# A change to a kernel

A Trainium2 kernel in raw Bass. Each change is traced through the code before it is run; then its result is given, and at the end why.

## The inputs

From the reference program:

~~~python
D_MODEL = 1024
BATCH = 1
SEQ = 256
DEPTH = 2
N_A_LAYERS = (DEPTH + 1) // 2
N_B_LAYERS = DEPTH // 2
N_DENSE = (DEPTH + 1) // 2
N_MOE = DEPTH // 2
MLA_HEADS = 8
QK_NOPE = 128
QK_ROPE = 64
V_HEAD = 128
Q_LORA = 384
KV_LORA = 256
ROPE_THETA = 10000.0
Q_BLOCK = 128
SWA_HEADS = 16
SWA_KV_HEADS = 2
SWA_HEAD_DIM = 64
WINDOW = 128
BLOCK = 128
REL_BUCKETS = 32
REL_MAX_DIST = 128
D_FF = 2816
N_EXPERTS = 8
TOP_K = 2
D_FF_EXPERT = 3584
EPS = 1e-6
NEG_INF = -1e30
kernel_name = "yoco_mla_swa_sink_t5_moe_trunk"
_drawn_inputs = setup_inputs
def setup_inputs(seed: int = 0) -> dict:
    key = jax.random.key(seed)
    ks = iter(jax.random.split(key, 40))
    f32 = jnp.float32
    def w(shape, fan_in):
        return jax.random.normal(next(ks), shape, f32) * (fan_in ** -0.5)
    def gain(shape):
        return 1.0 + 0.1 * jax.random.normal(next(ks), shape, f32)
    def small(shape, s=0.02):
        return s * jax.random.normal(next(ks), shape, f32)
    x = jax.random.normal(next(ks), (BATCH, SEQ, D_MODEL), f32)
    offset = jax.random.randint(next(ks), (BATCH, 1), 0, 1024, dtype=jnp.int32)
    positions = (offset + jnp.arange(SEQ, dtype=jnp.int32)[None, :]).astype(jnp.int32)
    kvw = SWA_KV_HEADS * SWA_HEAD_DIM
    return {
        "x": x,
        "positions": positions,
        "mla_w_in": w((N_A_LAYERS, D_MODEL, Q_LORA + KV_LORA + QK_ROPE), D_MODEL),
        "mla_g_q": gain((N_A_LAYERS, Q_LORA)),
        "mla_g_kv": gain((N_A_LAYERS, KV_LORA)),
        "mla_w_uq": w((N_A_LAYERS, Q_LORA, MLA_HEADS * (QK_NOPE + QK_ROPE)), Q_LORA),
        "mla_w_ukv": w((N_A_LAYERS, KV_LORA, MLA_HEADS * (QK_NOPE + V_HEAD)), KV_LORA),
        "mla_w_o": w((N_A_LAYERS, MLA_HEADS * V_HEAD, D_MODEL), MLA_HEADS * V_HEAD),
        "kv_g": gain((D_MODEL,)),
        "kv_w": w((D_MODEL, 2 * kvw), D_MODEL),
        "kv_b": small((2 * kvw,)),
        "swa_w_q": w((N_B_LAYERS, D_MODEL, SWA_HEADS * SWA_HEAD_DIM), D_MODEL),
        "swa_b_q": small((N_B_LAYERS, SWA_HEADS * SWA_HEAD_DIM)),
        "swa_sinks": small((N_B_LAYERS, SWA_HEADS), 0.5),
        "swa_w_o": w((N_B_LAYERS, SWA_HEADS * SWA_HEAD_DIM, D_MODEL), SWA_HEADS * SWA_HEAD_DIM),
        "swa_b_o": small((N_B_LAYERS, D_MODEL)),
        "rel_bias": small((REL_BUCKETS, SWA_HEADS), 0.5),
        "g_attn": gain((DEPTH, D_MODEL)),
        "g_ffn": gain((DEPTH, D_MODEL)),
        "ffn_w_gate": w((N_DENSE, D_MODEL, D_FF), D_MODEL),
        "ffn_w_up": w((N_DENSE, D_MODEL, D_FF), D_MODEL),
        "ffn_w_down": w((N_DENSE, D_FF, D_MODEL), D_FF),
        "moe_w_router": w((N_MOE, D_MODEL, N_EXPERTS), D_MODEL),
        "moe_w_gate": w((N_MOE, N_EXPERTS, D_MODEL, D_FF_EXPERT), D_MODEL),
        "moe_w_up": w((N_MOE, N_EXPERTS, D_MODEL, D_FF_EXPERT), D_MODEL),
        "moe_w_down": w((N_MOE, N_EXPERTS, D_FF_EXPERT, D_MODEL), D_FF_EXPERT),
        "g_final": gain((D_MODEL,)),
    }
def setup_inputs(seed=0):
    import zlib
    import numpy as np
    out = dict(_drawn_inputs(seed))
    spreads = {}
    factors = {'swa_b_q': 5.837, 'swa_sinks': 7.107}
    for name, (base, spread) in spreads.items():
        noise = np.random.default_rng([zlib.crc32(name.encode()), seed]).standard_normal(out[name].shape)
        drawn = base * np.exp(spread * noise) if base else spread * noise
        out[name] = __import__('jax').numpy.asarray(drawn.astype(out[name].dtype))
    for name, factor in factors.items():
        out[name] = (out[name] * factor).astype(out[name].dtype)
    return out
~~~

## The kernel

This version passes the check below. Parts that the changes do not touch are left out, as marked.

~~~python
from contextlib import ExitStack
import numpy as np
import concourse.bass as bass
from concourse import mybir
ALU = mybir.AluOpType
ACT = mybir.ActivationFunctionType
AX = mybir.AxisListType
F32 = mybir.dt.float32
F32R = mybir.dt.float32r
BF16 = mybir.dt.bfloat16
I32 = mybir.dt.int32
U32 = mybir.dt.uint32
P = 128
D = 1024
KD = D // P
S = 256
TT = S // P
EPS = 1e-6
# ... lines 19 to 31 left out
NE, DFE = 8, 3584
HALF_F = DFE // 2
CH = HALF_F // 4
TILES = HALF_F // P
Q = 32
SLOTS = 96
NARROW = 64
REST = SLOTS - NARROW
SWEEPS = -(-S // SLOTS)
ITEMS_MAX = NE * SWEEPS
# ... lines 42 to 48 left out
THIRDS = SLOTS // Q
LOOP_HEAD_AT = 144
C_ID, C_TRI, C_ONE, C_MLA, C_WIN, C_IOTA = 0, 128, 256, 384, 768, 1024
C_E8 = C_IOTA + SLOTS
# ... lines 53 to 57 left out
C_N = C_NEXT + SLOTS
# ... lines 59 to 66 left out
def constants():
# ... lines 68 to 77 left out
    c[:, C_IOTA:C_IOTA + SLOTS] = np.arange(SLOTS)
# ... lines 79 to 84 left out
    c[:, C_NEXT:C_NEXT + SLOTS] = np.arange(SLOTS) + 1
# ... lines 86 to 89 left out
class Semaphores:
    def __init__(self, sem):
# ... lines 92 to 114 left out
        self.rstd_ready = sem("rstd_ready")
        self.half_squares = sem("half_squares")
        self.eps_added = sem("eps_added")
        self.xn_ready = sem("xn_ready")
        self.xn_ready_a = sem("xn_ready_a")
        self.h_final = sem("h_final")
        self.gained_last = sem("gained_last")
        self.row_done = sem("row_done")
# ... lines 123 to 216 left out
        self.y_ready_a = sem("y_ready_a")
        self.y_ready_v = sem("y_ready_v")
# ... lines 219 to 227 left out
        self.sgt_ready = sem("sgt_ready")
        self.scat_mm = sem("scat_mm")
        self.h_added = sem("h_added")
def build(nc, x, positions, w_in, g_q, g_kv, w_uq, w_ukv, w_o, kv_g, kv_w, kv_b, swa_w_q, swa_b_q,
          swa_sinks, swa_w_o, swa_b_o, rel_bias, g_attn, g_ffn, f_gate, f_up, f_down, w_router,
          e_gate, e_up, e_down, g_final, consts, out):
    with ExitStack() as ctx:
# ... lines 235 to 241 left out
        ps = ctx.enter_context(nc.psum_tensor("ps", [P, 8, 512], F32))
# ... lines 243 to 245 left out
        h = sb("h", [P, TT, D])
        xn = sb("xn", [P, TT, D])
        xT = sb("xT", [P, KD, S])
# ... lines 249 to 255 left out
        stat = sb("stat", [P, 16])
# ... lines 257 to 269 left out
        ident = cst[:, C_ID:C_ID + P]
# ... lines 271 to 294 left out
        kT = xn[:].rearrange("p t n -> p (t n)").rearrange("p (k n) -> p k n", k=MH)
        v_rows = xT[:].rearrange("p k n -> p (k n)").rearrange("p (t n) -> p t n", t=TT)
# ... lines 297 to 305 left out
        xT_hi = over("xT_hi", [P, KD, S], "xT", 0)
# ... lines 307 to 314 left out
        bias1 = carve(AH * S, "p (k n) -> p k n", k=AH)
        onehot = sb("onehot", [P, 2, 3, P], BF16)
        assert used[0] <= 12288
        posq_i = sb("posq_i", [P, S], I32)
        posq = sb("posq", [P, S])
        posk_i = sb("posk_i", [P, 96], I32)
        posk = sb("posk", [P, 96])
        tabs_h = sb("tabs_h", [P, 2, 64])
        tabs = sb("tabs", [P, 64])
# ... lines 324 to 329 stand in the diff
        Q_BANK = (0, 5, 5, 5)
        SCORE_BANK, SOUT_BANK = (2, 3, 4, 7), 6
        def head_at(n):
            return 4 * (n // 4) + (0, 2, 1, 3)[n % 4]
        sqT = carve(G * S, "p (k n) -> p k n", k=G)
        skT = carve(S)
        sv = carve(TT * P, "p (t n) -> p t n", t=TT)
        spT = carve(4 * 3 * P, "p (k n) -> p k n", k=4)
        assert used[0] <= BIAS0
# ... lines 339 to 341 left out
        bo_row = xn[:, 0, :]
        used[0] = 0
        sel = carve(TT * SLOTS, "p (t n) -> p t n", t=TT)
        selg = carve(TT * SLOTS, "p (t n) -> p t n", t=TT)
        sgt = carve(TT * P, "p (t n) -> p t n", t=TT)
        xgT = carve(KD * SLOTS, "p (k n) -> p k n", k=KD)
        at_ysb = used[0]
        ysb = carve(D)
# ... lines 350 to 353 left out
        hhT = carve(2 * TILES * SLOTS, "p (a j n) -> p a j n", a=2, j=TILES)
# ... lines 355 to 357 left out
        gfin = xT2[:].rearrange("p k n -> p (k n)")[:, 0:D]
        assert at["xT2"] == at["xT"] + 4 * KD * S
        early_row = over("early_row", [P, PIECE], "xT", 0, F32)
# ... lines 361 to 390 left out
        units.append(("d", FCH - 1, 0, f_cols(FCH - 1) // P, D))
# ... lines 392 to 412 left out
        def ffn_piece(kind, c):
            name, n, last = "f%s%d" % (kind, c), f_cols(c), units_of(kind, c)[-1]
            if kind == "d":
                return (name, fd[:, 4 * c:4 * c + n // P, :], n // P, D, s.wlo_ready, last + 1)
            sem, count = (s.fgu_mm, 2) if name == "fg0" else (s.wlo_ready, last + 1)
# ... lines 418 to 423 left out
        stream += [
            ("kvw", kvw, KD, 256, s.sv_mm, 2),
            ("wq0", swq[:, 0:4, :], 4, D, s.sq_mm, 4),
            ("wq1", swq[:, 4:8, :], 4, D, s.sq_mm, 4),
# ... lines 428 to 452 left out
        pieces += [("d", half, part) for half in range(2) for part in range(TILES * D // PIECE)]
# ... lines 454 to 466 left out
        def piece_here(eng, i, m, first):
            if first and m in AHEAD_A:
                eng.wait_ge(s.ahead_loaded_a, 16 * len(AHEAD_A))
            elif first and m in AHEAD_B:
                eng.wait_ge(s.ahead_loaded_b, 16)
            elif first and m in AHEAD_C:
# ... lines 473 to 479 left out
        def down_row(r):
            c0 = (place(DOWN0, False) + D * r) % (LAPS * PIECE)
            return whole[:, c0:c0 + D]
        def down_pieces(r):
            return range(DOWN0 + D * r // PIECE, DOWN0 + (D * r + D - 1) // PIECE + 1)
        def last_down_row(m):
            return (PIECE * (m + 1 - DOWN0) - 1) // D
        def in_tail(r):
            return D * r + D > PIECE * (NP - DOWN0) - PIECE // 2
# ... lines 489 to 513 left out
        def _(sp):
            sp.dma_start(h[:, 0, :], x[0, 0:P, :]).then_inc(s.x_loaded0, 16)
            sp.dma_start(ident, consts[:, C_ID:C_ID + P]).then_inc(s.ident_loaded, 16)
            sp.dma_start(h[:, 1, :], x[0, P:2 * P, :]).then_inc(s.x_loaded1, 16)
            for n, (name, src, k, cols, _, _) in enumerate(stream):
                old = earlier_fill(n, slot_of[n])
                if old is not None:
                    sp.wait_ge(stream[old][4], stream[old][5])
                sp.dma_start(w_of(name), src).then_inc(slot_landed[slot_of[n]], 16)
                if name == "win_q":
                    sp.dma_start(cst[:, C_ID + P:C_N], consts[:, C_ID + P:C_N]).then_inc(s.consts_loaded, 16)
# ... lines 525 to 529 left out
            def room_for(i, m, first):
                if first and turn_of(m, True) < LAPS:
                    for sl in dense_under(m):
                        if sl >= 5:
                            sp.wait_ge(*used_up(NU - 1))
                        else:
                            sp.wait_ge(*stream[earlier_fill(DENSE, sl)][4:6])
                    return
                if not first and m < LAPS:
                    sp.wait_ge(s.down_mm, i * (2 * TILES) + (last_down_row(m + 2 * LAPS) + 2 - 2 * TILES))
# ... lines 540 to 545 left out
                if k < KD - 1:
                    sp.wait_ge(s.gu_read, i * (2 * KD - 2) + ((KD - 1) * (kind == "u") + k + 1))
                else:
                    sp.wait_ge(s.gate_mm if kind == "g" else s.up_mm, i * (2 * THIRDS) + 2 * THIRDS)
            def load_item(i, expert, first):
                for m in range(NP):
                    if first and m == 5:
                        sp.wait_ge(s.spT_mm, AH)
                        for ma, room in AHEAD_A.items():
                            sp.dma_start(room, piece_of_expert(ma, expert)).then_inc(s.ahead_loaded_a, 16)
                        sp.wait_ge(s.spv_mm, MH)
                        for ma, room in AHEAD_B.items():
                            sp.dma_start(room, piece_of_expert(ma, expert)).then_inc(s.ahead_loaded_b, 16)
                    if first and m == LAPS + 1:
                        sp.wait_ge(s.swo_mm, 4)
                        sp.wait_ge(s.router_mm, 2)
                        for ma, room in AHEAD_C.items():
                            sp.dma_start(room, piece_of_expert(ma, expert)).then_inc(s.ahead_loaded_c, 16)
# ... lines 564 to 566 left out
                    if m < NP - 1:
                        sp.dma_start(piece(m, first), piece_of_expert(m, expert)).then_inc(landing(m, first), 16)
                    else:
                        src, mid = piece_of_expert(m, expert), PIECE // 2
                        sp.dma_start(piece(m, first)[:, 0:mid], src[:, 0:mid]).then_inc(landing(m, first), 16)
                        sp.dma_start(piece(m, first)[:, mid:PIECE], src[:, mid:PIECE]).then_inc(s.tail_landed, 16)
            load_item(0, 0, True)
            sp.wait_ge(s.counts_ready, 1)
            sp.wait_ge(s.order_ready, 1)
            with sp.Fori(1, NE) as i:
                load_item(i, sp.value_load(order[0:1, bass.ds(i, 1)], min_val=0, max_val=NE - 1), False)
            items = sp.value_load(n_items[0:1, 0:1], min_val=NE, max_val=ITEMS_MAX)
            for sweep in range(1, SWEEPS):
                with sp.If(items > sweep * NE):
                    with sp.Fori(0, NE) as e:
                        load_item(e + sweep * NE, sp.value_load(order[0:1, bass.ds(e, 1)], min_val=0, max_val=NE - 1), False)
# ... lines 583 to 591 stand in the diff
        def _(pool):
            more = [
                (posq_i[:], positions[0:1, :].to_broadcast([P, S])),
                (kvb_row[:], kv_b[P:2 * P].rearrange("(a n) -> a n", a=1)),
                (wr[:, 0:KD, :], w_router[0].rearrange("(k p) e -> p k e", p=P)),
                (sinks_h[:], swa_sinks[0:1, :].to_broadcast([P, AH])),
            ]
            for kk in range(4):
                more.append((posk_i[32 * kk:32 * kk + 32, 0:64], positions[0:1, 64 * kk:64 * kk + 64].to_broadcast([32, 64])))
                more.append((posk_i[32 * kk:32 * kk + 32, 64:96], positions[0:1, 32 * kk:32 * kk + 32].to_broadcast([32, 32])))
            done = [0]
            def rstd(dst, src, n=1):
                done[0] += 1
                pool.wait_ge(s.ms_ready, done[0])
                nc.gpsimd.tensor_tensor(stat[:, dst:dst + n], stat[:, src:src + n], minus_half[:, 0:n], ALU.pow).then_inc(s.rstd_ready, 1)
            def rstd_rows():
                for t in range(TT):
                    rstd(4 + t, 2 + t)
            def rstd_of_halves(n, t):
                pool.wait_ge(s.half_squares, 4 * n + 2 * t + 1)
                nc.gpsimd.tensor_scalar(stat[:, 10 + t:11 + t], stat[:, 6 + t:7 + t], EPS, None, ALU.add).then_inc(s.eps_added, 1)
                rstd(4 + t, 2 + t)
            nc.gpsimd.memset(minus_half[:], -0.5).then_inc(s.pool_chain, 1)
            pool.wait_ge(s.pool_chain, 1)
            rstd_rows()
# ... lines 617 to 622 left out
            for kk in range(4):
                c = slice(AH * kk, AH * kk + AH)
# ... lines 625 to 631 left out
            for n in range(2):
                for t in range(TT):
                    rstd_of_halves(n, t)
            pool.wait_ge(s.sv_mm, 2)
            pool.dma_start(bo_row, swa_b_o[0:1, :].to_broadcast([P, D])).then_inc(s.rel_loaded, 16)
            pool.wait_ge(s.rel_loaded, 16 * 9)
            pool.wait_ge(s.xn_ready, 6)
            pool.wait_ge(s.xn_ready_a, 4)
            for t in range(TT):
                nc.gpsimd.tensor_tensor(h[:, t, :], h[:, t, :], bo_row, ALU.add).then_inc(s.bo_added, 1)
            pool.wait_ge(s.swo_mm, 2)
            for v in (slots[:, :, ITEMS_MAX:ITEMS_MAX + 1], ):
                nc.gpsimd.memset(v, -1.0).then_inc(s.cleared, 1)
            for v in (gates[:, :, ITEMS_MAX:ITEMS_MAX + 1], sgt[:]):
                nc.gpsimd.memset(v, 0.0).then_inc(s.cleared, 1)
# ... lines 647 to 654 stand in the diff
                act.activation(xn[:, t, :], h[:, t, :], ACT.Square, accum_out=stat[:, t:t + 1]).then_inc(s.ssq_ready, 1)
            loads = [
                (vecs[V_GA0:V_GA0 + 16, :], g_attn.rearrange("a (k n) -> (a k) n", n=P)),
                (vecs[V_GF0:V_GF0 + 16, :], g_ffn.rearrange("a (k n) -> (a k) n", n=P)),
                (vecs[V_KVG:V_KVG + 8, :], kv_g.rearrange("(k n) -> k n", n=P)),
                (vecs[V_GQ:V_GQ + 3, :], g_q[0].rearrange("(k n) -> k n", n=P)),
                (vecs[V_GKV:V_GKV + 2, :], g_kv[0].rearrange("(k n) -> k n", n=P)),
                (vecs[V_KVB:V_KVB + 1, :], kv_b[0:P].rearrange("(k n) -> k n", n=P)),
                (vecs[V_BQ:V_BQ + G, 0:HD], swa_b_q[0, 0:512].rearrange("(k n) -> k n", n=HD)),
# ... lines 664 to 668 left out
            def square_half(t, half, done, count, junk):
                act.wait_ge(done, count)
                act.activation(junk, h[:, t, half * 512:(half + 1) * 512], ACT.Square, scale=D ** -0.5,
                               accum_out=stat[:, 6 + 2 * half + t:7 + 2 * half + t]).then_inc(s.half_squares, 1)
            def mean_of_halves(n, t):
                act.wait_ge(s.half_squares, 4 * n + 2 * t + 2)
                act.wait_ge(s.eps_added, 2 * n + t + 1)
                act.activation(stat[:, 2 + t:3 + t], stat[:, 8 + t:9 + t], ACT.Identity, bias=stat[:, 10 + t:11 + t]).then_inc(s.ms_ready, 1)
            def scale_upper(n, t):
                act.wait_ge(s.rstd_ready, 5 + 2 * n + t)
                act.activation(xn[:, t, 512:D], h[:, t, 512:D], ACT.Copy, scale=stat[:, 4 + t:5 + t]).then_inc(s.xn_ready_a, 1)
# ... lines 680 to 688 left out
            for t in range(TT):
                act.wait_ge(s.latq_mm, t + 1)
                act.activation(cq[:, t, :], ps[:, 4 + t, 0:QL], ACT.Square, accum_out=stat[:, t:t + 1]).then_inc(s.ssq_ready, 1)
            for t in range(TT):
                act.wait_ge(s.latkv_mm, t + 1)
                act.activation(ckv[:, t, :], ps[:, 6 + t, 0:KVL], ACT.Square, accum_out=stat[:, 6 + t:7 + t]).then_inc(s.ssq_ready, 1)
# ... lines 695 to 700 left out
            for u in range(8):
                if u == 2:
                    act.wait_ge(s.cT_mm, 2)
                    for k in range(2):
                        act.activation(ckvT[:, k, :], ps[:, 0, k * S:(k + 1) * S], ACT.Copy, scale=gcol(V_GKV, k)).then_inc(s.ckvT_ready, 1)
# ... lines 706 to 717 left out
            for i in range(MH + 1):
                if i < MH:
                    act.wait_ge(s.negmax_ready, 2 * i + 2)
                    st = mstat[:, i, :]
                    act.activation(probs[:, i, 0:P], probs[:, i, 0:P], ACT.Exp, scale=MLA_SCALE, bias=st[:, 2:3],
                                   accum_out=st[:, 4:5]).then_inc(s.exp_ready, 1)
                    act.activation(probs[:, i, P:3 * P], probs[:, i, P:3 * P], ACT.Exp, scale=MLA_SCALE, bias=st[:, 3:4],
                                   accum_out=st[:, 5:6]).then_inc(s.exp_ready, 1)
# ... lines 726 to 730 left out
            def w_hi_part(q):
# ... lines 732 to 735 left out
                elif q >= 4:
# ... lines 737 to 740 left out
            for t in range(TT):
                for half in range(2):
                    square_half(t, half, s.h_attn0, 2 * t + half + 1, xn[:, t, half * 512:(half + 1) * 512])
                mean_of_halves(0, t)
# ... lines 745 to 764 left out
            for t in range(TT):
                for half in range(2):
                    square_half(t, half, s.fh_added, 4 * (FCH - 1) + 2 * t + half + 1, xn[:, t, half * 512:(half + 1) * 512])
                mean_of_halves(1, t)
# ... lines 769 to 779 left out
            def sexp(i):
# ... lines 781 to 783 left out
                act.activation(bias0[:, i, :], bias0[:, i, :], ACT.Exp, bias=sstat[:, 1, 0, i:i + 1],
                               accum_out=sstat[:, 4, 0, i:i + 1]).then_inc(s.sexp_ready, 1)
                act.activation(bias1[:, i, :], bias1[:, i, :], ACT.Exp, bias=sstat[:, 1, 1, i:i + 1],
                               accum_out=sstat[:, 4, 1, i:i + 1]).then_inc(s.sexp_ready, 1)
# ... lines 788 to 827 left out
            for t in range(TT):
                act.wait_ge(s.h_attn1, 2 * t + 2)
                act.activation(xn[:, t, :], h[:, t, :], ACT.Square, accum_out=stat[:, t:t + 1]).then_inc(s.ssq_ready, 1)
                act.wait_ge(s.ssq_ready, 7 + t)
                act.copy(xn[:, t, :], h[:, t, :]).then_inc(s.xn_ready, 1)
# ... lines 833 to 838 left out
            act.sem_inc(s.y_ready_a, 1)
            act.sem_inc(s.sgt_ready, 1)
            def upper_xgT(n):
                for j in range(4):
                    ins = act.activation(xgT[:, 4 + j, :], ps[:, GATHER_BANK + 1, j * SLOTS:(j + 1) * SLOTS], ACT.Copy, scale=gcol(V_GF1, 4 + j))
                ins.then_inc(s.xgT_ready_a, n)
            act.wait_ge(s.gath_first, 2)
            for j in range(4):
                ins = act.activation(xgT[:, j, :], ps[:, GATHER_BANK, j * SLOTS:(j + 1) * SLOTS], ACT.Copy, scale=gcol(V_GF1, j))
# ... lines 848 to 851 left out
            items = act.value_load(n_items[0:1, 0:1], min_val=NE, max_val=ITEMS_MAX)
            def act_item(i, narrow):
                n = 2 if narrow else THIRDS
                act.activation(stat[0:1, 12:13], cst[0:1, C_ONE:C_ONE + 1], ACT.Silu)
# ... lines 856 to 859 left out
                act.copy(sgt[0:SLOTS].rearrange("p t n -> p (t n)"), ps[0:SLOTS, 7, 0:S]).then_inc(s.sgt_ready, 1)
                act.wait_ge(s.gath_mm, i + 3)
                upper_xgT(1)
                act.wait_ge(s.down_mm, i * (2 * TILES) + (2 * TILES + 1))
                if narrow:
                    act.copy(ysb[0:NARROW, 0:512], ps[0:NARROW, DOWN_BANK, :]).then_inc(s.y_ready_a, 1)
                    return
                act.copy(ysb[NARROW:SLOTS, 512:1024], ps[SLOTS:P, DOWN_BANK, :]).then_inc(s.act_chain, 1)
                act.copy(ysb[0:SLOTS, 0:512], ps[0:SLOTS, DOWN_BANK, :]).then_inc(s.y_ready_a, 1)
            with act.Fori(0, items) as i:
                many = act.value_load(wide[0:1, bass.ds(i, 1)], min_val=0, max_val=1)
                with act.If(many > 0):
# ... lines 872 to 881 stand in the diff
            act.activation(xn[:, 1, 512:D], xn[:, 1, 512:D], ACT.Copy, scale=stat[:, 5:6]).then_inc(s.row_done_a, 1)
            act.wait_ge(s.row_done_a, 1)
            act.dma_start(orow[1][:, 512:D], xn[:, 1, 512:D]).then_inc(s.out_stored, 16)
        @block.tensor
        def _(pe):
            def rows_to_T(n, t, off):
                pe.wait_ge(s.xn_ready, 2 * n + t + 1)
                for k in range(KD):
                    if k == 4 and n >= 1:
                        pe.wait_ge(s.xn_ready_a, 2 * (n - 1) + t + 1)
                    mm = pe.transpose(ps[:, off + 2 * t + k // 4, (k % 4) * P:(k % 4 + 1) * P], xn[:, t, k * P:(k + 1) * P], ident)
# ... lines 893 to 896 left out
            pe.transpose(ps[:, 4, 0:V_N], vecs[:], ident[0:V_N, 0:V_N]).then_inc(s.vecT_mm, 1)
            rows_to_T(0, 1, 0)
            pe.wait_ge(s.vecT_ready, 1)
            def cq_T():
                pe.wait_ge(s.cq_ready, 2)
                for k in range(3):
                    for t in range(TT):
                        mm = pe.transpose(ps[:, k // 2, (k % 2) * S + t * P:(k % 2) * S + (t + 1) * P],
                                          cq[:, t, k * P:(k + 1) * P], ident)
                mm.then_inc(s.cT_mm, 1)
            for name, bank, n, sem in (("win_q", 4, QL, s.latq_mm), ("win_kv", 6, KVL + ROPE, s.latkv_mm)):
                weights_here(pe, name)
                w = w_of(name)
                for t in range(TT):
                    if (name, t) == ("win_kv", 1):
                        cq_T()
                    for k in range(KD):
                        if k % 4 == 0:
                            pe.wait_ge(s.xT_ready, 2 * t + 1 + k // 4)
                        mm = pe.matmul(ps[:, bank + t, 0:n], xT[:, k, t * P:(t + 1) * P], w[:, k, :],
# ... lines 917 to 919 left out
            for half in range(2):
                if half == 1:
                    pe.wait_ge(s.ckv_ready, 2)
                    for k in range(2):
                        for t in range(TT):
                            mm = pe.transpose(ps[:, 0, k * S + t * P:k * S + (t + 1) * P], ckv[:, t, k * P:(k + 1) * P], ident)
                    mm.then_inc(s.cT_mm, 1)
                    pe.wait_ge(s.krope_ready, 2)
                    for t in range(TT):
                        mm = pe.transpose(ps[:, 1, t * P:(t + 1) * P], kr[:, t, :], ident)
# ... lines 930 to 959 left out
            for k in range(4):
                for t in range(TT):
                    mm = pe.transpose(ps[:, 4 + k // 2, (k % 2) * S + t * P:(k % 2) * S + (t + 1) * P],
                                      qr[:, t, k * P:(k + 1) * P], ident)
# ... lines 964 to 986 left out
            def probs_T(i):
# ... lines 988 to 990 left out
                for b in range(3):
                    mm = pe.transpose(ps[:, 4 + i % 2, b * P:(b + 1) * P], probs[:, i, b * P:(b + 1) * P], ident)
# ... lines 993 to 1004 left out
            def wo_product(t, half, heads):
                out, c = ps[:, 2 * t + half, :], slice(t * P, (t + 1) * P)
# ... lines 1007 to 1036 left out
            def ffn_passes(out, lhs, rhs_hi, rhs_lo, nk, first, last, t):
                c = slice(t * P, (t + 1) * P)
# ... lines 1039 to 1042 left out
                for k in range(nk):
                    mm = pe.matmul(out, lhs[0][:, k, c], rhs_lo[:, k, :], start=False, stop=(last and k == nk - 1))
# ... lines 1045 to 1082 left out
            def ffn_T(c, t):
# ... lines 1084 to 1088 left out
                for j in range(f_cols(c) // P):
                    mm = pe.transpose(bank[:, j, :], fhh[:, t, j * P:(j + 1) * P], ident)
# ... lines 1091 to 1143 left out
            def sq_products(u):
# ... lines 1145 to 1148 left out
                for j in range(2):
                    g = 2 * u + j
                    for k in range(KD):
                        for v in range(KVH):
                            c0 = (v * G + g) * HD
                            mm = pe.matmul(ps[v * HD:(v + 1) * HD, Q_BANK[u], j * S:(j + 1) * S], wq[k // 4][:, k % 4, c0:c0 + HD],
                                           xT[:, k, :], start=(k == 0), stop=(k == KD - 1))
# ... lines 1156 to 1168 left out
            def sprobs_T(n):
# ... lines 1170 to 1173 left out
                pe.transpose(ps[:, n % 2, 0:P], bias0[:, i, :], ident)
                pe.transpose(ps[:, n % 2, P:2 * P], bias1[:, i, 0:P], ident)
                pe.transpose(ps[:, n % 2, 2 * P:3 * P], bias1[:, i, P:2 * P], ident).then_inc(s.spT_mm, 1)
            def spv(p):
# ... lines 1178 to 1183 left out
                for w, c0, p0, first, last in ((v0, 0, 0, True, True), (v0, P, P, True, False), (v1, P, 2 * P, False, True)):
                    for j in range(2):
                        mm = pe.matmul(o[64 * j:64 * j + 64, c0:c0 + P], w, spT[:, (2 * p + j) % 4, p0:p0 + P], start=first, stop=last)
# ... lines 1187 to 1190 left out
            def swo_product(n, tiles, first, last):
                t, half = n // 2, n % 2
                w = w_of("swo%d" % half)
                for k in tiles:
                    mm = pe.matmul(ps[:, SWO_BANK[n], :], soT[:, k, t * P:(t + 1) * P], w[:, k, :],
                                   start=(first and k == tiles[0]), stop=(last and k == tiles[-1]))
                if last:
# ... lines 1198 to 1246 left out
            def keep_busy(bank, n):
                pe.matmul(ps[:, bank, 0:n], ident, cst[:, 0:n], start=True, stop=True)
            def h_to_T(t, half):
                pe.wait_ge(s.h_attn1, 2 * t + half + 1)
                for j in range(4):
                    k = 4 * half + j
                    mm = pe.transpose(ps[:, HT_BANK[2 * t + half], j * P:(j + 1) * P], h[:, t, k * P:(k + 1) * P], ident)
                mm.then_inc(s.hT_mm, 1)
            def router(t, half):
                pe.wait_ge(s.hT_ready, 2 * t + half + 1)
                for k in range(4 * half, 4 * half + 4):
                    mm = pe.matmul(ps[:, 2, t * KD * NE:(t + 1) * KD * NE], xT[:, k, t * P:(t + 1) * P],
# ... lines 1259 to 1283 left out
            def gather(between=None):
                for k in range(KD):
                    if between and k == 5:
                        between()
                    for t in range(TT):
                        mm = pe.matmul(ps[:, GATHER_BANK + k // 4, (k % 4) * SLOTS:(k % 4 + 1) * SLOTS], xn[:, t, k * P:(k + 1) * P], sel[:, t, :],
# ... lines 1290 to 1293 left out
            def wide_step(bank, slots, left, right, first, last):
                thirds = [slots[:, 32 * j:32 * j + 32] for j in range(3)]
                for j in range(3):
                    pe.matmul(ps[32 * j:32 * j + 32, bank, :], thirds[j], left, start=first, stop=last)
                pe.matmul(ps[SLOTS:P, bank, :], thirds[2], right, start=first, stop=last)
                for j, cols in ((0, 0), (1, 0), (0, LASTQ), (1, LASTQ)):
                    q = 32 * j + cols // 4
                    mm = pe.matmul(ps[q:q + 32, bank + 1, 0:LASTQ], thirds[j], right[:, cols:cols + LASTQ], start=first, stop=last)
                return mm
            def products(i, kind, k, narrow, first_item):
# ... lines 1304 to 1311 left out
                first, last = k == 0, k == KD - 1
                for a in range(2):
                    for j in range(n):
                        if kind == "u" and first:
                            pe.wait_ge(s.sg_ready, i * (2 * THIRDS) + done_at(a, j, n))
                        lhs = xgT[:, k, Q * j:Q * j + Q]
                        for q in range(4):
                            c0 = (4 * a + q) * CH
                            mm = pe.matmul(ps[Q * q:Q * q + Q, bank_of(a, j), 0:CH], lhs, w[:, c0:c0 + CH], start=first, stop=last)
                        if last:
# ... lines 1322 to 1337 stand in the diff
                              start=True, stop=True).then_inc(s.scat_mm, 1)
            def scatter_T(i):
                pe.wait_ge(s.selg_ready, i * 2 + 3)
                pe.wait_ge(s.h_added, i * 4 + 5)
                pe.transpose(ps[0:SLOTS, 7, 0:P], selg[:, 0, :], ident)
                pe.transpose(ps[0:SLOTS, 7, P:2 * P], selg[:, 1, :], ident).then_inc(s.sgt_mm, 1)
            def down(i, half, j, narrow, first_item):
                r = half * TILES + j
                for m in down_pieces(r):
# ... lines 1347 to 1350 left out
                if r == 0:
                    pe.wait_ge(s.sgt_ready, i + 2)
# ... lines 1353 to 1355 left out
                first, last = r == 0, r == 2 * TILES - 1
                if narrow:
                    lhs = hhT[:, half, j, 0:NARROW]
                    pe.matmul(ps[0:NARROW, DOWN_BANK, :], lhs, w[:, 0:512], start=first, stop=last)
                    mm = pe.matmul(ps[64:64 + NARROW, DOWN_BANK + 1, :], lhs, w[:, 512:1024], start=first, stop=last)
                else:
                    mm = wide_step(DOWN_BANK, hhT[:, half, j, :], w[:, 0:512], w[:, 512:1024], first, last)
                mm.then_inc(s.down_mm, 1)
            for q in (s.down_mm, s.gath_mm, s.gath_first, s.sgt_mm, s.scat_mm):
# ... lines 1365 to 1372 left out
            items = found[0]
            def pe_item(i, narrow, first):
                for k in range(KD):
                    products(i, "g", k, narrow, first)
                    if k == 2:
                        scatter(i, 0, nothing=first)
                    if k == 4:
                        scatter(i, 1, nothing=first)
# ... lines 1381 to 1391 left out
            many = pe.value_load(wide[0:1, 0:1], min_val=0, max_val=1)
            with pe.If(many < 1):
                pe_item(0, True, True)
            with pe.Else():
                pe_item(0, False, True)
            with nc.Fori(1, items, engines=[mybir.EngineType.PE], hint_back_edge=True,
                         head_slot={mybir.EngineType.PE: LOOP_HEAD_AT}) as i:
                many = pe.value_load(wide[0:1, bass.ds(i, 1)], min_val=0, max_val=1)
                with pe.If(many < 1):
# ... lines 1401 to 1408 stand in the diff
            def link(ins):
                chain[0] += 1
                ins.then_inc(s.dve_chain, 1)
                dve.wait_ge(s.dve_chain, chain[0])
            squares, norms = [0], [0]
            def mean_squares(dst, src, width, n=1, tiles=1):
                squares[0] += tiles
                norms[0] += 1
                dve.wait_ge(s.ssq_ready, squares[0])
                dve.tensor_scalar(stat[:, dst:dst + n], stat[:, src:src + n], 1.0 / width, EPS, ALU.mult, ALU.add).then_inc(s.ms_ready, 1)
            def norm_rows(t, gain=None):
                mean_squares(2 + t, t, D)
                dve.wait_ge(s.rstd_ready, norms[0])
                if gain is None:
                    dve.tensor_scalar(xn[:, t, :], h[:, t, :], stat[:, 4 + t:5 + t], None, ALU.mult).then_inc(s.xn_ready, 1)
                else:
                    dve.scalar_tensor_tensor(out=xn[:, t, :], in0=h[:, t, :], scalar=stat[:, 4 + t:5 + t], in1=gain,
                                             op0=ALU.mult, op1=ALU.mult).then_inc(s.xn_ready, 1)
            def scale_lower(t):
                norms[0] += 1
                dve.wait_ge(s.rstd_ready, norms[0])
                dve.tensor_scalar(xn[:, t, 0:512], h[:, t, 0:512], stat[:, 4 + t:5 + t], None, ALU.mult).then_inc(s.xn_ready, 1)
# ... lines 1431 to 1440 left out
            def reduced(dst, quarter):
                link(dve.tensor_scalar(ang[:, 1], ang[:, 0], float(1 / TWO_PI), quarter, ALU.mult, ALU.add))
                link(dve.tensor_scalar(ang[:, 1], ang[:, 1], MAGIC, MAGIC, ALU.add, ALU.subtract))
                link(dve.scalar_tensor_tensor(out=ang[:, 2], in0=ang[:, 1], scalar=-C1, in1=ang[:, 0], op0=ALU.mult, op1=ALU.add))
                link(dve.scalar_tensor_tensor(out=ang[:, 2], in0=ang[:, 1], scalar=-C2, in1=ang[:, 2], op0=ALU.mult, op1=ALU.add))
                link(dve.scalar_tensor_tensor(out=ang[:, 2], in0=ang[:, 1], scalar=-C3, in1=ang[:, 2], op0=ALU.mult, op1=ALU.add))
                link(dve.tensor_scalar(ang[:, 2], ang[:, 2], quarter * TWO_PI, PI_LO, ALU.add, ALU.min))
# ... lines 1448 to 1451 left out
            evac_xT(0, 0, 0, xT, V_GA0)
            evac_xT(0, 1, 0, xT, V_GA0)
# ... lines 1454 to 1462 left out
            dve.wait_ge(s.rstd_ready, 3)
            for t in range(TT):
                dve.tensor_scalar(cq[:, t, :], ps[:, 4 + t, 0:QL], stat[:, 12 + t:13 + t], None, ALU.mult).then_inc(s.cq_ready, 1)
# ... lines 1466 to 1469 left out
            dve.wait_ge(s.rstd_ready, 4)
            for t in range(TT):
                dve.tensor_scalar(ckv[:, t, :], ps[:, 6 + t, 0:KVL], stat[:, 14 + t:15 + t], None, ALU.mult).then_inc(s.ckv_ready, 1)
            dve.wait_ge(s.sincos_ready, 2)
            for t in range(TT):
# ... lines 1475 to 1483 left out
                link(dve.tensor_tensor(krv[:, 0, HALF:ROPE], c, d, ALU.add))
# ... lines 1485 to 1491 left out
            for t in range(TT):
# ... lines 1493 to 1506 left out
                dve.tensor_tensor(o[:, :, HALF:ROPE], a, b, ALU.add).then_inc(s.qrope_ready, 1)
# ... lines 1508 to 1511 left out
            def mla_max(i):
                dve.wait_ge(s.score_mm, i + 1)
                st = mstat[:, i, :]
                dve.tensor_tensor(probs[:, i, :], ps[:, i % 4, 0:3 * P], cst[:, C_MLA:C_MLA + 3 * P], ALU.add).then_inc(s.s_ready, 1)
# ... lines 1516 to 1540 left out
            link(dve.tensor_scalar(posk[:], posk[:], cst[:, C_THR:C_THR + 1], None, ALU.add))
# ... lines 1542 to 1551 left out
            def add_out(n, mm, done, bank=(0, 1, 2, 3)):
                t, half = n // 2, n % 2
                dve.wait_ge(mm, n + 1)
                hv = h[:, t, half * 512:(half + 1) * 512]
                dve.tensor_tensor(hv, hv, ps[:, bank[n], :], ALU.add).then_inc(done, 1)
            def w_lo_part(q):
# ... lines 1558 to 1562 left out
                elif q >= 4:
                    dve.wait_ge(*used_up(q - 2))
                dve.tensor_tensor(lo, w, hi.bitcast(F32), ALU.subtract).then_inc(s.wlo_ready, 1)
            def evac_xT_split(t):
# ... lines 1567 to 1571 left out
                for b in range(2):
                    part = (slice(None), slice(4 * b, 4 * b + 4), slice(t * P, (t + 1) * P))
# ... lines 1574 to 1592 left out
            def bias_out(r):
                dve.wait_ge(s.bias_mm, r + 1)
                for dst, c0, nj, m, n in ((bias1, 0, 2, C_WIN, S), (bias0, 128, 1, C_WIN + P, P)):
# ... lines 1596 to 1598 left out
                    dve.tensor_tensor(o, src, mask.unsqueeze(3).to_broadcast([P, nj, 4, AH]), ALU.add).then_inc(s.bias_ready, 1)
# ... lines 1600 to 1613 left out
            def ffn_add(n):
                c, t, half, _ = downs[n]
                dve.wait_ge(s.fdown_mm, n + 1)
                hv = h[:, t, half * 512:(half + 1) * 512]
# ... lines 1618 to 1620 left out
                dve.tensor_tensor(hv, hv, ps[:, 5 + n % 2, :], ALU.add).then_inc(s.fh_added, 1)
# ... lines 1622 to 1648 left out
            evac_xT(2, 0, 0, xT, V_GA1)
            evac_xT(2, 1, 0, xT, V_GA1)
            def swa_scores(q):
                for i in range(4 * q, 4 * q + 4):
                    dve.wait_ge(s.sscore_mm, i + 1)
                    b = SCORE_BANK[i % 4]
                    dve.scalar_tensor_tensor(out=bias0[:, i, :], in0=ps[:, b, 0:P], scalar=SWA_SCALE, in1=bias0[:, i, :],
                                             op0=ALU.mult, op1=ALU.add).then_inc(s.ss_ready, 1)
                    dve.scalar_tensor_tensor(out=bias1[:, i, :], in0=ps[:, b, P:3 * P], scalar=SWA_SCALE, in1=bias1[:, i, :],
                                             op0=ALU.mult, op1=ALU.add).then_inc(s.ss_ready, 1)
                c = slice(4 * q, 4 * q + 4)
# ... lines 1660 to 1666 left out
            def swa_norm(q):
                c = slice(4 * q, 4 * q + 4)
                dve.wait_ge(s.sexp_ready, 8 * q + 8)
                dve.wait_ge(s.esink_ready, q + 1)
                link(dve.tensor_tensor(sstat[:, 6, :, c], sstat[:, 4, :, c], sstat[:, 3, :, c], ALU.add))
# ... lines 1672 to 1685 left out
            def evac_hT(t, half):
                dve.wait_ge(s.hT_mm, 2 * t + half + 1)
                src = ps[:, HT_BANK[2 * t + half], :].rearrange("p (k n) -> p k n", k=4)
                dve.tensor_copy(xT[:, 4 * half:4 * half + 4, t * P:(t + 1) * P], src).then_inc(s.hT_ready, 1)
# ... lines 1690 to 1694 left out
            mean_squares(2, 0, D)
# ... lines 1696 to 1698 left out
            mean_squares(3, 1, D)
            dve.wait_ge(s.cleared, 3)
            for q in (s.sel_ready, s.selg_ready, s.y_ready_v, s.xgT_ready_v, s.h_added):
# ... lines 1702 to 1714 left out
            dve.tensor_tensor(mask, o1, o2, ALU.add).then_inc(s.route_mask, 1)
            link(dve.tensor_tensor(z[:, :, 0:1], top[:, :, 1:2], top[:, :, 0:1], ALU.subtract))
            dve.wait_ge(s.rstd_ready, norms[0])
            dve.tensor_tensor(z[:, :, 0:1], z[:, :, 0:1], stat[:, 4:6].unsqueeze(2), ALU.mult).then_inc(s.gate_arg, 1)
            dve.wait_ge(s.route_cum_mm, 1)
            cum = rt[:, :, 64:72]
            link(dve.scalar_tensor_tensor(out=cum, in0=ps[:, 1, 0:TT * NE].rearrange("p (t n) -> p t n", t=TT), scalar=1.0, in1=mask,
                                          op0=ALU.add, op1=ALU.mult))
            for t in range(TT):
                dve.tensor_scalar(sel[:, t, :], cst[:, C_NEXT:C_NEXT + SLOTS], cum[:, t, 0:1], stat[:, 4 + t:5 + t], ALU.is_equal, ALU.mult).then_inc(s.sel_ready, 1)
# ... lines 1725 to 1729 left out
            def in_order(dst, v, n):
# ... lines 1731 to 1733 left out
                return dve.tensor_reduce(dst, part, AX.X, ALU.add)
            dve.tensor_reduce(top_count, counts, AX.X, ALU.max)
            link(dve.scalar_tensor_tensor(out=key, in0=counts, scalar=NARROW + 0.5, in1=cst[:, C_KEY:C_KEY + NE], op0=ALU.is_ge, op1=ALU.add))
            for w in range(1, SWEEPS):
                dve.tensor_scalar(more[:, w - 1:w], top_count, w * SLOTS + 0.5, float(NE), ALU.is_ge, ALU.mult)
            link(dve.tensor_tensor(below, key.unsqueeze(2).to_broadcast([P, NE, NE]), key.unsqueeze(1).to_broadcast([P, NE, NE]), ALU.is_gt))
            dve.tensor_reduce(rt[:, 0, 28:29], more, AX.X, ALU.add)
            link(dve.tensor_reduce(rank, below, AX.X, ALU.add))
            dve.tensor_scalar(n_items[:, 0:1], rt[:, 0, 28:29], float(NE), None, ALU.add)
# ... lines 1743 to 1745 left out
            for w in range(SWEEPS):
                wide_w = dve.tensor_scalar(wide[:, w * NE:(w + 1) * NE], placed, w * SLOTS + NARROW + 0.5, None, ALU.is_ge)
# ... lines 1748 to 1753 left out
            for w in range(SWEEPS):
                link(dve.tensor_scalar(slots[:, :, w * NE:(w + 1) * NE], moved[:, 1:3, :], -1.0 - w * SLOTS, None, ALU.add))
            dve.wait_ge(s.gate_exp, 1)
            link(dve.tensor_scalar(z[:, :, 2:3], z[:, :, 1:2], 1.0, None, ALU.add))
# ... lines 1758 to 1761 left out
            link(dve.tensor_tensor(g1, g1, o2, ALU.add))
# ... lines 1763 to 1765 left out
            iota = cst[:, C_IOTA:C_IOTA + SLOTS]
            items = dve.value_load(n_items[0:1, 0:1], min_val=NE, max_val=ITEMS_MAX)
            def add_rows(i, j, done=s.h_added):
                t, half = j // 2, j % 2
                dve.wait_ge(s.scat_mm, i * 4 + (j + 2))
                hv = h[:, t, half * 512:(half + 1) * 512]
                dve.tensor_tensor(hv, hv, ps[:, SCATTER_BANK[j], :], ALU.add).then_inc(done, 1)
            def dve_item(i, narrow):
                n = 2 if narrow else THIRDS
                for j in range(4):
                    add_rows(i, j)
# ... lines 1777 to 1780 left out
                for t in range(TT):
                    dve.tensor_scalar(sel[:, t, :], iota, slots[:, t, bass.ds(i + 1, 1)], stat[:, 4 + t:5 + t], ALU.is_equal, ALU.mult).then_inc(s.sel_ready, 1)
# ... lines 1783 to 1798 left out
                dve.tensor_tensor(xgT[:, 0:4, :], ps[:, GATHER_BANK, 0:4 * SLOTS].rearrange("p (k n) -> p k n", k=4),
                                  vecT[:, V_GF1:V_GF1 + 4].unsqueeze(2).to_broadcast([P, 4, SLOTS]), ALU.mult).then_inc(s.xgT_ready_v, 1)
                dve.wait_ge(s.down_mm, i * (2 * TILES) + (2 * TILES + 1))
                if narrow:
                    dve.tensor_copy(ysb[0:NARROW, 512:1024], ps[64:64 + NARROW, DOWN_BANK + 1, :]).then_inc(s.y_ready_v, 1)
                else:
                    dve.tensor_copy(ysb[0:NARROW, 512:768], ps[0:NARROW, DOWN_BANK + 1, 0:LASTQ]).then_inc(s.y_last, 1)
                    dve.tensor_copy(ysb[0:NARROW, 768:1024], ps[64:64 + NARROW, DOWN_BANK + 1, 0:LASTQ]).then_inc(s.y_ready_v, 1)
            with dve.Fori(0, items) as i:
                many = dve.value_load(wide[0:1, bass.ds(i, 1)], min_val=0, max_val=1)
                with dve.If(many > 0):
# ... lines 1810 to 1825 stand in the diff
def kernel(**inputs):
    import concourse.bacc as bacc
    from concourse.bass_utils import run_bass_kernel_spmd
    nc = bacc.Bacc("TRN2", target_bir_lowering=False, num_devices=1)
    arrays, args = {}, []
    for name in _INS:
        a = np.ascontiguousarray(inputs[name])
        arrays["in_" + name] = a
        args.append(nc.dram_tensor("in_" + name, a.shape, mybir.dt.from_np(a.dtype), kind="ExternalInput").ap())
    arrays["consts"] = constants()
    args.append(nc.dram_tensor("consts", (P, C_N), F32, kind="ExternalInput").ap())
    args.append(nc.dram_tensor("out_0", (1, S, D), F32, kind="ExternalOutput").ap())
# ... lines 1838 to 1840 left out
~~~

## The check

Each version is built for the chip and then run in the instruction-level simulator with its race detector on. The run must end, and the outputs must be finite and agree with the reference within bounds. A version can fail by a data race, a semaphore race, a deadlock, NaN or inf, wrong values, a read of memory that it has not written, or a refusal by the build. The simulator fills memory that was never written with NaN and refuses most reads of bytes that still belong to an earlier tile.

## Change 1, to the kernel above

~~~diff
--- before.py
+++ after.py
@@ -324,6 +324,7 @@
         tab_parts = sb("tab_parts", [P, 3, 64], BF16)
         used[0] = 0
         SCATTER_BANK = (6, 7, 6, 7)
+        LAST_BANK = (0, 1, 2, 3)
         SWO_BANK = (5, 3, 4, 7)
         HT_BANK = (0, 1, 6, 0)
         GATHER_BANK, DOWN_BANK = 4, 6
@@ -583,9 +584,9 @@
                 with sp.Else():
                     sp.nop()
             rows = out[0].rearrange("(t p) d -> t p d", p=P)
-            sp.wait_ge(s.row_done, 1)
+            sp.wait_ge(s.row_done, 2)
             sp.dma_start(rows[0], xn[:, 0, :]).then_inc(s.out_stored, 16)
-            sp.wait_ge(s.row_done, 2)
+            sp.wait_ge(s.row_done, 3)
             sp.dma_start(rows[1][:, 0:512], xn[:, 1, 0:512]).then_inc(s.out_stored, 16)
             sp.wait_ge(s.out_stored, 48)
         @block.gpsimd
@@ -647,8 +648,7 @@
             rstd_rows()
             pool.wait_ge(s.gu_read, KD - 1 + 6)
             pool.dma_start(gfin, g_final.rearrange("(a n) -> a n", a=1).to_broadcast([P, D])).then_inc(s.rel_loaded, 16)
-            rstd_of_halves(2, 0)
-            rstd_of_halves(2, 1)
+            rstd_rows()
         @block.scalar
         def _(act):
             def squares(t):
@@ -872,10 +872,14 @@
                     act_item(i, False)
                 with act.Else():
                     act_item(i, True)
-            for t in range(TT):
-                for half in range(2):
-                    square_half(t, half, s.h_final, 2 * t + half + 1, xT[:].rearrange("p k n -> p (k n)")[:, half * 512:(half + 1) * 512])
-                mean_of_halves(2, t)
+            junk = xT[:].rearrange("p (j k) n -> p j (k n)", j=4)
+            for j in range(3):
+                square_half(j // 2, j % 2, s.h_final, j + 1, junk[:, j, :])
+                if j == 1:
+                    mean_of_halves(2, 0)
+            act.wait_ge(s.scat_mm, items * 4 + 5)
+            act.activation(junk[:, 3, :], ps[:, LAST_BANK[3], :], ACT.Square, scale=D ** -0.5, accum_out=stat[:, 9:10]).then_inc(s.half_squares, 1)
+            mean_of_halves(2, 1)
             orow = out[0].rearrange("(t p) d -> t p d", p=P)
             act.wait_ge(s.gained_last, 1)
             act.wait_ge(s.rstd_ready, 12)
@@ -1322,16 +1326,14 @@
                             mm.then_inc(s.gate_mm if kind == "g" else s.up_mm, step_of(a, j, n))
                 if not last:
                     mm.then_inc(s.gu_read, 1)
-            def scatter(i, t, last=False, nothing=False):
+            def scatter(i, t, nothing=False):
                 if t == 0:
                     pe.wait_ge(s.y_ready_a, i + 1)
                     pe.wait_ge(s.y_ready_v, i + 1)
                     pe.wait_ge(s.sgt_ready, i + 1)
                 for half in range(2):
                     j = 2 * t + half
-                    if t == 1 and last:
-                        pe.wait_ge(s.h_final, half + 1)
-                    elif t == 1:
+                    if t == 1:
                         pe.wait_ge(s.h_added, i * 4 + (half + 2))
                     pe.matmul(ps[:, SCATTER_BANK[j], :], sgt[0:SLOTS, t, :],
                               cst[0:SLOTS, 0:512] if nothing else ysb[0:SLOTS, half * 512:(half + 1) * 512],
@@ -1401,8 +1403,15 @@
                     pe_item(i, True, False)
                 with pe.Else():
                     pe_item(i, False, False)
-            scatter(items, 0, True)
-            scatter(items, 1, True)
+            pe.wait_ge(s.h_added, items * 4 + 1)
+            pe.matmul(ps[:, LAST_BANK[3], :], ident, h[:, 1, 512:D], start=True, stop=False)
+            pe.wait_ge(s.y_ready_a, items + 1)
+            pe.wait_ge(s.y_ready_v, items + 1)
+            pe.wait_ge(s.sgt_ready, items + 1)
+            for j in range(4):
+                t, half = j // 2, j % 2
+                pe.matmul(ps[:, LAST_BANK[j], :], sgt[0:SLOTS, t, :], ysb[0:SLOTS, half * 512:(half + 1) * 512],
+                          start=(j < 3), stop=True).then_inc(s.scat_mm, 1)
         @block.vector
         def _(dve):
             chain = [0]
@@ -1810,16 +1819,28 @@
                     dve_item(i, False)
                 with dve.Else():
                     dve_item(i, True)
-            for j in range(4):
-                add_rows(items, j, s.h_final)
             dve.wait_ge(s.rel_loaded, 16 * 10)
-            dve.wait_ge(s.h_final, 4)
-            dve.tensor_tensor(xn[:, 1, 512:D], h[:, 1, 512:D], gfin[:, 512:D], ALU.mult).then_inc(s.gained_last, 1)
-            for t, c in ((0, slice(0, D)), (1, slice(0, 512))):
-                norms[0] += 1
-                dve.wait_ge(s.rstd_ready, norms[0])
+            def with_eps(t):
+                dve.wait_ge(s.half_squares, 8 + 2 * t + 1)
+                dve.tensor_scalar(stat[:, 10 + t:11 + t], stat[:, 6 + t:7 + t], EPS, None, ALU.add).then_inc(s.eps_added, 1)
+            def out_rows(t, c):
                 dve.scalar_tensor_tensor(out=xn[:, t, c], in0=h[:, t, c], scalar=stat[:, 4 + t:5 + t], in1=gfin[:, c],
                                          op0=ALU.mult, op1=ALU.mult).then_inc(s.row_done, 1)
+            for j in range(3):
+                t, half = j // 2, j % 2
+                dve.wait_ge(s.scat_mm, items * 4 + (j + 2))
+                hv = h[:, t, half * 512:(half + 1) * 512]
+                dve.tensor_tensor(hv, hv, ps[:, LAST_BANK[j], :], ALU.add).then_inc(s.h_final, 1)
+            with_eps(0)
+            dve.wait_ge(s.scat_mm, items * 4 + 5)
+            dve.tensor_tensor(xn[:, 1, 512:D], ps[:, LAST_BANK[3], :], gfin[:, 512:D], ALU.mult).then_inc(s.gained_last, 1)
+            dve.wait_ge(s.h_final, 3)
+            dve.wait_ge(s.rstd_ready, 11)
+            out_rows(0, slice(0, 512))
+            with_eps(1)
+            out_rows(0, slice(512, D))
+            dve.wait_ge(s.rstd_ready, 12)
+            out_rows(1, slice(0, 512))
 _INS = ["x", "positions", "mla_w_in", "mla_g_q", "mla_g_kv", "mla_w_uq", "mla_w_ukv", "mla_w_o", "kv_g", "kv_w", "kv_b",
         "swa_w_q", "swa_b_q", "swa_sinks", "swa_w_o", "swa_b_o", "rel_bias", "g_attn", "g_ffn", "ffn_w_gate", "ffn_w_up",
         "ffn_w_down", "moe_w_router", "moe_w_gate", "moe_w_up", "moe_w_down", "g_final"]
~~~

### Trace

1. The hunks, in the diff's order.
- `LAST_BANK = (0, 1, 2, 3)` gives the closing scatter its own PSUM banks, in place of 6, 7, 6, 7.
- SP waits for `row_done` 2 and then 3, where it waited for 1 and then 2.
- Pool drops `rstd_of_halves(2, t)` for `rstd_rows()`, so its last two EPS additions go.
- ACT squares three half rows of `h` into separate parts of `xT`. The fourth square reads `ps[:, LAST_BANK[3], :]`, with its sum in `stat[:, 9:10]`.
- `scatter` loses its `last` argument.
- PE ends with an identity product of `h[:, 1, 512:D]` in bank 3, then four scatter products in banks 0 to 3.
- DVE takes over the EPS addition, adds only three half rows into `h`, gains the fourth straight from PSUM, and writes the output in three pieces.

2. Does `scat_mm` count right? The passing `add_rows` waits for `i * 4 + (j + 2)`, so the counter starts at 1 and every item adds 4. The new loop increments once per j and the identity product not at all. From 4*items+1 the values are +2, +3, +4, +5. DVE waits for `items * 4 + (j + 2)` with j = 0..2, and both ACT and DVE wait for `items * 4 + 5`. With items = 8 these are 34, 35, 36 and 37, all reached.

3. Does PE read a settled `h[:, 1, 512:D]`? `h_added` starts at 1 and each `dve_item` adds 4, so `pe.wait_ge(s.h_added, items * 4 + 1)` covers the last item's adds. After that DVE writes only j = 0, 1, 2, so nothing overwrites the half row while PE reads it.

4. Are banks 0 to 3 free? The gate and up products use `bank_of(a, j)`, whose definition is left out. Waits in `down` at lines 1347 to 1350 and 1353 to 1355 are left out too. If they cover the reads of the product banks before `hhT` is used, PE's program order carries that to the closing products. On the printed lines no other reader of these banks remains after `down`. The gather and down banks, 4 to 7, are not in the new set.

5. Is the accumulation in bank 3 sound? The identity product has `start=True, stop=False`. Products for j = 0..2 start in banks 0..2, and j = 3 has `start=False`. The Trainium skill's PSUM page says a starting matmul clears bits only in its own bank and quadrants, so bank 3 keeps its bits and j = 3 adds. The shapes are [128,128] by [128,512], then [96,128] by [96,512], within one bank each. The operands `sgt` and `ysb` are guarded by the three `items + 1` waits, as the removed calls of `scatter` had them.

6. Does the removed `h_final` wait in `scatter` leave a hole? It guarded the reuse of banks 6 and 7 for j = 2 and 3. The four new products have four different banks, so no reuse exists. The loop calls keep their `h_added` wait.

7. Do the statistic counters meet? Earlier rounds give `half_squares` 8 and `eps_added` 4.
- Squares j = 0, 1, 2 make 9, 10, 11, and the PSUM square makes 12.
- `with_eps(0)` waits for 9 and makes `eps_added` 5; `mean_of_halves(2, 0)` waits for 10 and 5.
- `with_eps(1)` waits for 11 and makes 6; `mean_of_halves(2, 1)` waits for 12 and 6.
- Column `6 + 2*1 + 1` is 9, which is the new `accum_out`.

Pool and DVE both increment `eps_added`, but DVE's fifth follows `half_squares` 9, which ACT issues after its own wait for 4. No wait can be met by the wrong engine's increment.

8. Is there a cycle? DVE waits for `rstd_ready` 11 before `with_eps(1)`. That value needs Pool's `rstd`, which needs `mean_of_halves(2, 0)`, which needs `eps_added` 5, already given. Beyond that, ACT's squares j = 2 and 3 need only `h_final` 3 and `scat_mm`. Then `with_eps(1)` releases `mean_of_halves(2, 1)` and `rstd_ready` 12. The chain ends. `row_done` reaches 3 and SP's waits split after both row 0 pieces.

9. Are `junk` and the output buffers legal? `xT` is [P, 8, 256]; with j = 4 each part is 2*256 = 512 columns. `gfin` begins at `at["xT"] + 4 * KD * S`, just past it. Weight pieces put over `xT` earlier were consumed by PE before the `scat_mm` that precedes `h_final`. `xn` is read by the gathers, which precede the closing products on PE; the skill's TensorE page states that MATMULs complete in order, so DVE's writes to `xn` after `scat_mm` follow.

10. Who reads bank 3 at the end? ACT:
`act.activation(junk[:, 3, :], ps[:, LAST_BANK[3], :], ACT.Square, ...)`
and DVE:
`dve.tensor_tensor(xn[:, 1, 512:D], ps[:, LAST_BANK[3], :], gfin[:, 512:D], ALU.mult)`.
Each follows the same `scat_mm` value, `items * 4 + 5`. Does anything order one after the other? ACT's last dependence on DVE before its read is `eps_added` 5 and `h_final` 3, both given before DVE's read. ACT's `gained_last` wait stands after its square. DVE's last dependence on ACT before its read is `half_squares` 9, the first square; the 11 and `rstd_ready` 11 come afterwards. So neither direction has an edge.

11. Does that matter for two reads? The skill's PSUM page says ScalarE and VectorE reading one bank and quadrant together raise the collision error, and that colliding reads return wrong data. Both accesses cover all 128 partitions of bank 3. The likely times are near: after `with_eps(0)` DVE reads at once, while ACT has the mean and the j = 2 square first, so the two may miss each other in a given run. The order is still not enforced. Elsewhere the printed evacuations split by bank, as ACT on `DOWN_BANK` and DVE on `DOWN_BANK + 1`.

12. Weighing: counters, accumulation, operands and buffers close. The one fault is the unordered pair of reads of bank 3 by ACT and DVE, a PSUM bank conflict. The forecast is a race report on that pair; the doubt is whether the detector counts two reads that happen not to overlap in time.

Verdict before the run: it fails with a data race (chance of passing: 40 in 100).

### Result

The version failed with a data race.

~~~text
PsumBankConflict: PSUM bank conflict (core 0): Activation READ(ps) and the earlier DVE READ(ps) both use PSUM bank 3, partitions 0-31, and nothing orders them: the earlier instruction is DVE instruction #722 and engine Activation is only synchronized with DVE instructions through #721.
Prior Instruction I-7324 : DVE TensorTensor wait:S[scat_mm]>=R[DVE_tmp_7321] out=[dt.float32@xn_set+1536:[[2048, 128], [1, 512]]] in=[dt.float32@ps_set+1536:[[4096, 128], [1, 512]], dt.float32@xT2_set+512:[[2048, 128], [1, 512]]] op=AluOpType.mult  update:S[gained_last]++1
Current Instruction I-1444 : ACT Activation wait:S[scat_mm]>=R[Activation_tmp_1441] out=[dt.float32@xT_set+1536:[[2048, 128], [1, 512]], dt.float32@stat_set+9:[[16, 128], [1, 1]]] in=[dt.float32@ps_set+1536:[[4096, 128], [1, 512]], 0, 0.03125, 0] func=ActivationFunctionType.Square  update:S[half_squares]++1
~~~

## Trying a fix

Step 10 names this fault: the message's DVE TensorTensor I-7324 (#722) and ACT Square I-1444 are its two reads of bank 3, ordered only through #721. ACT must wait for I-7324's `gained_last` increment before the square; that keeps DVE's early read and adds no semaphore.

~~~diff
--- before.py
+++ after.py
@@ -879,4 +879,5 @@
                     mean_of_halves(2, 0)
             act.wait_ge(s.scat_mm, items * 4 + 5)
+            act.wait_ge(s.gained_last, 1)
             act.activation(junk[:, 3, :], ps[:, LAST_BANK[3], :], ACT.Square, scale=D ** -0.5, accum_out=stat[:, 9:10]).then_inc(s.half_squares, 1)
             mean_of_halves(2, 1)
~~~

DVE's read increments `gained_last` on completion, so the new wait puts the ACT square after it. DVE reaches that read needing only `half_squares` 9, `scat_mm` and the `gfin` load, all available without the fourth square, so no cycle forms. No count or space changes, and the later wait for 1 remains valid. What remains is a fault hidden behind this one, such as an output mismatch or a semaphore race near the end; the printed counts close. Chance of passing: 88 in 100.

The patched version passed the check.

The pass confirms that ACT's wait for `gained_last` supplies the missing order, with no deadlock and no further fault that the check can see; the patched version was not run on a chip. The patch cures the fault. It gives up only the freedom of ACT's fourth square to start before DVE's product completes. The whole change stays.

## Why change 1 failed

The rule is the one in the Trainium skill's page on PSUM: a ScalarE read and a VectorE read of one bank and quadrant may not overlap, even though neither writes. Before the change DVE alone read the closing scatter's products from PSUM. It added all four half rows into `h`, and ACT squared them from SBUF after `h_final`. A chip would be harmed whenever the reads overlap, with `PSUM_COLLISION` and wrong data.

The trace in hindsight. The forecast was right, and step 10 decided it. One aside in step 11 is too wide: the printed evacuations do not all split by bank. ACT's squares into `cq` and `ckv` and DVE's scalings of them read the same banks 4 to 7, and there `ssq_ready` orders DVE after ACT.

Step 4 rested on left-out lines: `bank_of` and part of `down`. The patched version keeps those banks and passes the check.

Step 12 doubted whether reads that miss each other in time are counted. The message speaks only of order: it reports that "nothing orders them" and names no overlap in time.

To carry over. To carry over, when a change lets ScalarE and VectorE both access one PSUM bank and quadrant, reads included, check that one access starts only after the other completes, for example by a wait on the semaphore that the other increments or through a chain of waits. A shared wait on the producing matmul orders neither access against the other.
